# A change to a kernel

A Trainium2 kernel in raw Bass. Each change is traced through the code before it is run; then its result is given, and at the end why.

## The inputs

From the reference program:

~~~python
D_MODEL = 1024
BATCH = 1
SEQ = 256
DEPTH = 2
N_MIXERS = 2
HEAD_DIM = 64
N_HEADS = D_MODEL // HEAD_DIM
ATTN_WIDTH = N_HEADS * HEAD_DIM
ROPE_THETA = 10000.0
NORM_EPS = 1e-6
NSA_KV_HEADS = 2
NSA_GROUP = N_HEADS // NSA_KV_HEADS
NSA_KV_WIDTH = NSA_KV_HEADS * HEAD_DIM
NSA_BRANCHES = 3
CMP_LEN = 32
CMP_STRIDE = 16
CMP_HIDDEN = 256
SLC_LEN = 64
SLC_TOP = 16
WIN_LEN = 512
NSA_IN = ATTN_WIDTH + 6 * NSA_KV_WIDTH + ATTN_WIDTH + NSA_BRANCHES * N_HEADS
SLC_Q_BLOCK = 32
WIN_Q_BLOCK = 128
DIL_PATTERNS = ((128, 1), (512, 4), (2048, 16))
DIL_GROUP_HEADS = (N_HEADS - 2 * (N_HEADS // 3), N_HEADS // 3, N_HEADS // 3)
DIL_IN = 4 * ATTN_WIDTH
DIL_Q_BLOCK = 32
DEPTH_2 = 1
CONV_A_WIDTH = 512
CONV_A_K = 3
DN_HEADS = 8
DN_DK = 128
DN_DV = 128
DN_CONV_K = 5
CHUNK = 64
DN_QK = DN_HEADS * DN_DK
DN_VW = DN_HEADS * DN_DV
N_BRANCH = 2
D_FF = 2816
N_MOD = 9
EPS = 1e-6
IN_COLS = sum(SPLIT_SIZES)
SPLIT_OFFSETS = tuple(int(v) for v in np.cumsum(SPLIT_SIZES)[:-1])
def setup_inputs(seed=0):
    out = dict(first_inputs(seed))
    for name, value in second_inputs(seed + 1).items():
        if name != "x":
            out[name + "_2"] = value
    return out
def setup_inputs(seed=0):
    import zlib
    import numpy as np
    out = dict(_drawn_inputs(seed))
    spreads = {}
    factors = {'norm_g': 3.882,
     'ada_b': 3.415,
     'nsa_pe_k': 8.0,
     'nsa_pe_v': 7.076,
     'nsa_ck_w1': 3.04,
     'nsa_ck_w2': 2.987,
     'norm_ffn1_2': 5.51,
     'norm_mix_2': 2.919,
     'a_log_fwd_2': 2.958,
     'dn_norm_2': 63.535,
     'norm_ffn2_2': 21.918,
     'norm_final_2': 8.697}
    for name, (base, spread) in spreads.items():
        noise = np.random.default_rng([zlib.crc32(name.encode()), seed]).standard_normal(out[name].shape)
        drawn = base * np.exp(spread * noise) if base else spread * noise
        out[name] = jnp.asarray(drawn.astype(out[name].dtype))
    for name, factor in factors.items():
        out[name] = (out[name] * factor).astype(out[name].dtype)
    return out
~~~

## The kernel

This version passes the check below. Parts that the changes do not touch are left out, as marked.

~~~python
from contextlib import ExitStack
import numpy as np
import concourse.bass as bass
from concourse import mybir
P = 128
T = 256
TT = T // P
D = 1024
KC = D // P
NH, DH = 16, 64
G, HG = 2, 8
SCALE = DH ** -0.5
CMP_LEN, CMP_STRIDE, CMP_HIDDEN = 32, 16, 256
NCMP = (T - CMP_LEN) // CMP_STRIDE + 1
D_FF = 2816
FFN_OUTS = D_FF // 256
FC = D_FF // P
DN_HEADS, DN_D = 8, 128
CONV_A = 512
EPS = 1e-6
NEG = -1e30
FLOOR = -1e25
F32 = mybir.dt.float32
F32R = mybir.dt.float32r
ALU = mybir.AluOpType
ACT = mybir.ActivationFunctionType
AX = mybir.AxisListType.X
CHUNKS = 2
UNIT = 512 * CHUNKS
RING = 6
SPLIT = 4
POOL_STAGES = ()
SUMS = 4
TURN_IN_UNIT = 12
TURN_BEHIND = (16, 10, 4)
# ... lines 36 to 41 stand in the diff
def constants():
    p = np.arange(P)
    parts, where, at = [], {}, 0
    def add(name, a):
        nonlocal at
        a = np.asarray(a, np.float32).reshape(P, -1)
        parts.append(a)
        where[name] = (at, at + a.shape[1])
        at += a.shape[1]
    add("ident", np.eye(P))
    add("ones", np.ones((P, P)))
    add("minus_half", np.full((P, 1), -0.5))
    add("half", np.full((P, 1), 0.5))
    q = P + p[:, None]
    k = np.arange(T)[None, :]
    causal = k <= q
    add("mask_causal", np.where(causal, 0.0, NEG))
    add("mask_window", np.where(causal & (q - k <= 128), 0.0, NEG))
    add("mask_4", np.where(causal & ((q - k) % 4 == 0), 0.0, NEG))
    add("mask_16", np.where(causal & ((q - k) % 16 == 0), 0.0, NEG))
    t = p[:, None] + P * np.arange(TT)[None, :]
    cmp_end = CMP_STRIDE * np.arange(NCMP) + CMP_LEN - 1
    add("mask_cmp", np.where(cmp_end[None, None, :] <= t[:, :, None], 0.0, NEG))
    half = DH // 2
    inv = (np.float32(10000.0) ** (-np.arange(half, dtype=np.float32) / np.float32(half))).astype(np.float32)
    ang = (t.astype(np.float32)[:, :, None] * inv[None, None, :]).astype(np.float32)
    cos, sin = np.cos(ang), np.sin(ang)
    add("rope_cos", np.concatenate([cos, cos], -1))
    add("rope_sin", np.concatenate([-sin, sin], -1))
    add("head_block", np.where(p[:, None] // NCMP == np.arange(HG)[None, :], 1.0, 0.0))
    row, col = p[:, None] % HALF, np.arange(HALF)[None, :]
    add("ident_half", row == col)
    for lv in range(N_LEVELS):
        s = 1 << lv
        add(f"level_{lv}", (row // (2 * s) == col // (2 * s)) & (row // s != col // s))
    j, i = p[:, None], p[None, :]
    add("incl_fwd", np.where(j <= i, 0.0, NEG))
    add("incl_bwd", np.where(j >= i, 0.0, NEG))
    add("cum_fwd", j <= i)
# ... lines 81 to 87 left out
class Plan:
    def __init__(self, stages):
        self.units = []
        self.count = {"split": 0, "pe": 0, "ada": 0}
        self.outputs = {}
# ... lines 93 to 97 left out
        for kind, key, lots, freers in stages:
            first = len(self.units)
# ... lines 100 to 110 left out
            units = list(range(first, len(self.units)))
# ... lines 112 to 133 left out
        for stage, j, units in ((*key, units) for key, (_, units) in self.outputs.items()):
            for i, u in enumerate(units):
                if self.units[u][1] == "split":
                    on_pool = stage in POOL_STAGES and i % 2 and (stage, j) not in NORMED or (stage, j) in BESIDE
                    who = "pool" if on_pool else "dve"
                    self.rest_of[u] = who
        for u, (_, consumer, _) in enumerate(self.units):
# ... lines 141 to 145 left out
    def add_output(self, key, freers, last):
        pair = 3 if key in BESIDE else (1 + sum(p < 2 for p in self.pair)) % 2
# ... lines 148 to 170 left out
def first_stages(A):
# ... lines 172 to 179 left out
        src = (ada0, ada1, a2)[min(n // 6, 2)]
        c = 512 * (n - 6 * min(n // 6, 2))
        return ("ada", ("ada", n), column_units([(src, c, 512)], 512, KC), None)
    def gemm(stage, j, ap, c, n, freers, kc=KC):
# ... lines 184 to 186 left out
    s = [("ada_mix", order, [next(lots[n]) for n in order], None)]
# ... lines 188 to 200 left out
    s += [gemm("nsa_out", j, o, 512 * j, 512, gated) for j in range(2)]
    for j in range(6):
        s.append(gemm("dil", j, dw, 512 * j, 512, dve if j < 4 else act))
        if j:
            s.append(ada(11 + j))
    s.append(beside([(("dil", 6 + j), dw, 512 * (6 + j)) for j in range(2)], range(17, 19), 1))
    s += [gemm("dil_out", j, do, 512 * j, 512, gated) for j in range(2)]
# ... lines 208 to 247 left out
def left_order(last_block):
    names = [("norm0", 4), ("nsa_o", 4), ("norm1", 4), ("dil_o", 4)]
# ... lines 250 to 264 left out
def build(nc, A, const_ap, out, last_block=2):
    ctx = ExitStack()
    with ctx:
# ... lines 268 to 359 left out
        plan = Plan(stages)
# ... lines 361 to 367 left out
        def turn_count(name, b):
            i = TURN_AT[name, b]
            return sum(e == TURNS[i][2] for n, _, e in TURNS[:i + 1] if n == "norm0" or (n, 0) not in LEFT_AT)
# ... lines 371 to 406 left out
        def stream_ahead(who, stage, j, more=1):
# ... lines 408 to 410 left out
        def gemm(pe, stage, j, left, ready, n, kc_total=KC):
            for _ in gemm_steps(pe, stage, j, left, ready, n, kc_total):
                pass
        def gemm_steps(pe, stage, j, left, ready, n, kc_total=KC, by_tile=0, hi_first=False):
            o, units = plan.outputs[stage, j]
            first_use = ready not in lefts_used
            lefts_used.add(ready)
# ... lines 418 to 449 left out
            for part in span[:len(span) - by_tile]:
                if first_use:
                    await_left(pe, LEFT_AT[ready, (part[1] + part[2] - 1) // 2])
# ... lines 453 to 455 left out
            for tt in range(TT if by_tile else 0):
                for part in span[len(span) - by_tile:]:
                    if first_use:
                        await_left(pe, LEFT_AT[ready, 2 * tt + part[1] // 4])
# ... lines 460 to 476 left out
        def await_output(eng, stage, j, tt):
            o, units = plan.outputs[stage, j]
            for who in ("dve", "act"):
                if eng is ENG[who] and (stage, j) not in BESIDE and (tt or (stage, j) not in NORMED):
# ... lines 481 to 508 left out
        def await_turns_read(eng, name, banks):
            if (name, 0) in LEFT_AT and name != "norm0":
# ... lines 511 to 567 left out
        def ada_direct(pe, n, first, last):
            acc = bank[n][:, 0:16]
            for i, u in enumerate(plan.outputs["ada", n][1]):
                if not first <= i < last:
# ... lines 572 to 630 left out
        def norm0_pe(pe, banks=range(4)):
            pe.wait_ge(xn_ready["dve"], 1)
            pe.wait_ge(xn_ready["act"], 1)
            turn_tokens(pe, "norm0", lambda tt, c: xn[:, tt, c * P:(c + 1) * P], banks)
        def norm0_left_dve(dve):
            dve.wait_ge(mod_ready, 4)
            for b in range(6):
                if b < 4:
                    await_turn(dve, "norm0", b)
                    if b >= 2:
                        dve.wait_ge(left_lo, LEFT_AT["norm0", b - 2] + 1)
                    for h in range(2):
                        c = 2 * b + h
                        ins = dve.tensor_scalar(left_tmp[:, b % 2, h * T:(h + 1) * T],
                                                turn_bank("norm0", b)[:, h * T:(h + 1) * T],
                                                mod_scale[:, 0, c:c + 1], mod_shift[:, 0, c:c + 1], ALU.mult, ALU.add)
                    ins.then_inc(turn_read["dve"], 1)
                if 1 <= b < 5:
                    left_rest(dve, "norm0", b - 1, left_tmp[:, (b - 1) % 2, :], lhs_pair)
        def norm0_left_act(act):
            for b in range(4):
                act.wait_ge(turn_read["dve"], turn_count("norm0", b))
                left_round(act, left_tmp[:, b % 2, :], lhs_pair(b)[0])
        RESIDUALS = ("nsa_out", "dil_out", "ffn1_down", "mix_out", "ffn2_down")
        A_HALF, B_HALF = slice(0, 512), slice(512, D)
        def stat_at(layer, field, tt, gained=False):
# ... lines 657 to 695 left out
        def square(act, layer, tt, half, gained=False):
# ... lines 697 to 775 left out
        def norm_dve(dve, layer, link):
            last, first = plan.outputs[RESIDUALS[layer], 1][1], plan.outputs[NORMED[layer]][1]
# ... lines 778 to 784 left out
            stream_to("dve", first[1])
            split_left_dve(dve, layer, 1, 0)
            stream_to("dve", first[2])
            split_left_dve(dve, layer, 1, 1)
            stream_to("dve", first[3])
        def norm_act(act, layer):
            last, first = plan.outputs[RESIDUALS[layer], 1][1], plan.outputs[NORMED[layer]][1]
# ... lines 792 to 795 left out
            stream_to("act", first[0])
            shift_left_act(act, layer, 0, 0)
            stream_to("act", first[1])
            shift_left_act(act, layer, 0, 1)
            square_tile_act(act, layer, 1)
            stream_to("act", first[3])
# ... lines 802 to 808 left out
        def into_norm(pe, layer, left, ready, kc_total=KC):
            last = gemm_steps(pe, RESIDUALS[layer], 1, left, ready, 512, kc_total, by_tile=4)
            first = gemm_steps(pe, *NORMED[layer], from_lhs, f"norm{layer + 1}", 512, by_tile=4, hi_first=True)
            tile = 3 * KC
            for _ in range(6 * (kc_total - KC) + tile + TURN_BEHIND[0]):
                next(last)
            norm_turn(pe, layer, 0, 0)
            for _ in last:
                pass
            norm_turn(pe, layer, 0, 1)
            for _ in range(TURN_BEHIND[1]):
                next(first)
            norm_turn(pe, layer, 1, 0)
            for _ in range(TURN_BEHIND[2]):
                next(first)
            norm_turn(pe, layer, 1, 1)
            for _ in first:
                pass
# ... lines 827 to 844 left out
        nsa = Space()
# ... lines 846 to 850 left out
        z_act = nsa.take(TT, D)
# ... lines 852 to 860 left out
        nsa_o = q_plain
# ... lines 862 to 871 left out
        s_cmp = late.take(TT, NH, NCMP)
        p_cmp = late.take(TT, NH, NCMP)
        m_cmp, d_cmp, w_cmp = [late.take(TT, NH) for _ in range(3)]
        p_cmpT = late.take(TT, G, P)
        class Attention:
            def __init__(self, name, space, probsT, items):
                self.name, self.items, n = name, items, len(items)
                self.steps, self.groups = n // 2, n // HP
                self.masked = space.take(2, 3 * P)
                self.probs = space.take(2, 3 * P)
                self.probsT = probsT
                self.top = space.take(n, TT)
                self.bias = space.take(n, TT)
                self.den = space.take(n, TT)
                self.rden = space.take(self.groups, TT, HP)
                self.weight = space.take(self.groups, TT, HP)
                assert space.at <= nsa_rope_end
                self.scored = sem(name + "_scored")
                self.masked_done = sem(name + "_masked")
                self.bias_ready = sem(name + "_bias_ready")
                self.exp_done = sem(name + "_exp_done")
                self.probs_turned = sem(name + "_probs_turned")
                self.probsT_ready = [sem(name + "_probsT_act"), sem(name + "_probsT_dve")]
                self.pv_done = sem(name + "_pv_done")
                self.pv_read = sem(name + "_pv_read")
            def results(self, grp):
                free = bank[0] if grp == self.groups - 1 else bank[4 + grp % 2]
                return free.rearrange("p (t h d) -> p t h d", t=TT, h=HP)
            def pe(self, pe, products, n_products):
                n, done = len(self.items), 0
                for p in range(self.steps + 2):
                    for part in range(4):
                        if part == 0 and p < self.steps:
                            self.scores(pe, p)
                        j = 2 * p - 2 + part // 2
                        if part % 2 == 0 and 0 <= j < n:
                            self.turn_probs(pe, j)
                        if part % 2 == 1 and 0 <= j - 2 < n:
                            self.weigh_values(pe, j - 2)
# ... lines 911 to 918 stand in the diff
                    pe.wait_ge(self.masked_done, 2 * p)
                for i, (q, k, _, _) in enumerate(pair):
                    pe.matmul(bank[i][:, 0:P], q(0), k()[:, 0:P], start=True, stop=True)
                for i, (q, k, _, _) in enumerate(pair):
                    pe.matmul(bank[i][:, P:3 * P], q(1), k(), start=True, stop=True).then_inc(self.scored, 1)
            def turn_probs(self, pe, j):
                pe.wait_ge(self.exp_done, j + 1)
                if j >= 2:
                    pe.wait_ge(self.probsT_ready[j % 2], j // 2)
                for b in range(3):
                    mm = pe.transpose(bank[2 + j % 2][:, b * P:(b + 1) * P],
                                      self.probs[:, j % 2, b * P:(b + 1) * P], ident)
                mm.then_inc(self.probs_turned, 1)
            def weigh_values(self, pe, j):
                grp = j // HP
                pe.wait_ge(self.probsT_ready[j % 2], j // 2 + 1)
                if j % HP == 0 and grp >= 2:
                    pe.wait_ge(self.pv_read, grp - 1)
                v, pT = self.items[j][3], self.probsT[:, j % 4, :]
                o = self.results(grp)[:, :, j % HP, :]
                pe.matmul(o[:, 0, :], pT[:, 0:P], v(0), start=True, stop=True)
                pe.matmul(o[:, 1, :], pT[:, P:2 * P], v(0), start=True, stop=False)
                pe.matmul(o[:, 1, :], pT[:, 2 * P:3 * P], v(1), start=False, stop=True).then_inc(self.pv_done, 1)
            def dve(self, dve, link, weigh, beside, last_masked, first_half):
                n = len(self.items)
                for p in range(self.steps + 2):
                    if p < self.steps:
                        for i in (2 * p, 2 * p + 1):
                            self.mask(dve, i)
                        dve.wait_ge(self.masked_done, 2 * p + 2)
                        dve.tensor_scalar(self.bias[:, 2 * p:2 * p + 2, :], self.top[:, 2 * p:2 * p + 2, :], -SCALE, None,
                                          ALU.mult).then_inc(self.bias_ready, 1)
                        beside(2 * p)
                        if p == self.steps - 1:
                            last_masked()
                    if 0 <= 2 * p - 1 < n:
                        self.copy_turned(dve, 2 * p - 1)
                    if p == self.steps:
                        first_half()
# ... lines 958 to 975 left out
            def act(self, act, beside):
                for p in range(self.steps + 1):
                    if p < self.steps:
                        act.wait_ge(self.bias_ready, p + 1)
                        self.exps(act, 2 * p)
                    if p:
                        self.copy_turned(act, 2 * p - 2)
                    if p < self.steps:
                        self.exps(act, 2 * p + 1)
                        beside(p)
# ... lines 986 to 997 left out
        def beside_products(pe, stage, js, ready, pause):
            for i, j in enumerate(js):
                for _ in range(pause if i else 0):
                    yield
                yield from gemm_steps(pe, stage, j, from_lhs, ready, 512)
# ... lines 1003 to 1009 left out
        nsa_att = Attention("nsa_att", Space(0), nsa_probsT, [nsa_item(kT, v, g, h) for g in range(G)
# ... lines 1011 to 1021 left out
        ROPES = [("nsa", 2), ("nsa", 3), ("nsa", 0), ("nsa", 1), ("dil", 0), ("dil", 1), ("dil", 2), ("dil", 3)]
# ... lines 1023 to 1053 left out
        def nsa_dve(dve, link):
# ... lines 1055 to 1137 left out
            for i in range(4):
                tt, g = i // 2, i % 2
                dve.wait_ge(cmp_pv_done, i + 1)
                dve.tensor_tensor(nsa_o[:, tt, HG * g:HG * g + HG, :],
# ... lines 1142 to 1144 left out
            def weigh(grp):
                g, branch, h = grp // 4, 1 + grp // 2 % 2, HP * (grp % 2)
                nsa_att.reciprocal(dve, grp, link)
                gt = gates.rearrange("p t (h b) -> p t h b", b=3)[:, :, HG * g + h:HG * g + h + HP, branch]
                link(dve.tensor_tensor(nsa_att.weight[:, grp, :, :], nsa_att.rden[:, grp, :, :], gt, ALU.mult))
                dve.wait_ge(nsa_att.pv_done, HP * (grp + 1))
                if grp >= 2:
                    dve.wait_ge(o_added, grp - 1)
                weight = nsa_att.weight[:, grp, :, :].rearrange("p t (h o) -> p t h o", o=1)
                dve.tensor_tensor(o_part[:, grp % 2, :, :, :], nsa_att.results(grp),
                                  weight.broadcast_to([P, TT, HP, DH]), ALU.mult).then_inc(nsa_att.pv_read, 1)
            out_units = plan.outputs["nsa_out", 0][1]
            def gated(half):
                c = slice(512 * half, 512 * half + 512)
                await_z(dve, "nsa", half)
                o = nsa_o.rearrange("p t h d -> p t (h d)")[:, :, c]
                dve.tensor_tensor(o, o, z_act[:, :, c], ALU.mult).then_inc(o_ready, 1)
# ... lines 1162 to 1164 left out
            nsa_att.dve(dve, link, weigh, lambda i: ada_beside(8, i), lambda: None, first_half)
            last = nsa_att.groups - 1
            o = nsa_o[:, :, NH - HP:NH, :]
            dve.wait_ge(nsa_att.pv_read, last + 1)
            link(dve.tensor_tensor(o, o, o_part[:, last % 2, :, :, :], ALU.add))
            turned_left_dve(dve, "nsa_o", range(2))
# ... lines 1171 to 1174 left out
            turned_left_dve(dve, "nsa_o", range(2, 4))
            stream_ahead("dve", "nsa_out", 0)
# ... lines 1177 to 1179 left out
        def nsa_act(act):
            for tt in range(TT):
                await_output(act, "nsa", 2, tt)
                await_rotation(act, 2, tt)
                act.copy(v_slc[:, tt, :, :], gemm_bank("nsa", 2, tt)[:, 3 * P:4 * P].rearrange(
                    "p (g d) -> p g d", g=G)).then_inc(bank_free["act", tt], 1)
            for tt in range(TT):
                await_output(act, "nsa", 3, tt)
                await_rotation(act, 3, tt)
                act.copy(v_win[:, tt, :, :], gemm_bank("nsa", 3, tt)[:, P:2 * P].rearrange("p (g d) -> p g d", g=G))
                act.activation(gates[:, tt, :], gemm_bank("nsa", 3, tt)[:, 256:304],
                               ACT.Sigmoid).then_inc(bank_free["act", tt], 1)
            stream_ahead("act", "nsa", 0, 0)
            await_turn(act, "vc")
            b = turn_bank("vc")
            act.copy(vc_next[0:DH, :, :], b[0:DH, :].rearrange("p (g t) -> p g t", g=G))
            act.copy(vc_next[DH:P, :, 0:T - 1],
                     b[DH:P, :].rearrange("p (g t) -> p g t", g=G)[:, :, 1:T]).then_inc(turn_read["act"], 1)
            read_turns("act", "kw", lambda b: kwT.rearrange("p g t -> p (g t)"), [0])
            for j in range(2):
                stream_end["act"] = plan.outputs["ada", 7][1][-1]
                for tt in range(TT):
                    await_output(act, "nsa", j, tt)
                    await_rotation(act, j, tt)
                    act.copy(q_plain[:, tt, 8 * j:8 * j + 8, :], gemm_bank("nsa", j, tt).rearrange(
                        "p (h d) -> p h d", d=DH)).then_inc(bank_free["act", tt], 1)
            stream_end["act"] = None
            act.wait_ge(pe_units, plan.units[plan.outputs["cmp", 0][1][-1]][2] + 1)
            act.activation(hidden[0:G * NCMP, 0, :], bank[6][0:G * NCMP, 0:CMP_HIDDEN], ACT.Silu)
            act.wait_ge(pe_units, plan.units[plan.outputs["cmp", 1][1][-1]][2] + 1)
            act.activation(hidden[0:G * NCMP, 1, :], bank[7][0:G * NCMP, 0:CMP_HIDDEN],
                           ACT.Silu).then_inc(hidden_act, 1)
            stream_to("act", plan.outputs["nsa", 4][1][1])
            read_turns("act", "qp", lambda b: qpT[:, 2 * b:2 * b + 2, :].rearrange("p c t -> p (c t)"), range(4))
            read_turns("act", "qr", lambda b: qrT[:, 2 * b:2 * b + 2, :].rearrange("p c t -> p (c t)"), range(4))
            act.wait_ge(cmp_shifted, 1)
            act.activation(p_cmp, s_cmp, ACT.Exp, scale=SCALE).then_inc(cmp_exp, 1)
            if turn_reader("pc") == "act":
                n = HG * NCMP
# ... lines 1219 to 1227 stand in the diff
            if take:
                take_beside(act, stage, {"nsa": 4, "dil": 6}[stage], z)
            stream_to("act", units[min(unit, len(units) - 1)])
        def take_beside(act, stage, j, z):
            c = 512 * (j % 2)
            for tt in range(TT):
                await_output(act, stage, j, tt)
                act.copy(z[:, tt, c:c + 512], gemm_bank(stage, j, tt)[:, :]).then_inc(bank_free["act", tt], 1)
        def await_z(dve, stage, half):
            if half == 0:
                dve.wait_ge(z_silu, 1 if stage == "nsa" else 2)
                return
            for tt in range(TT):
# ... lines 1241 to 1256 stand in the diff
        def nsa_pool(pool):
            rope_add(pool, ("nsa", 2), lambda tt: [ks2[:, tt, :, 0, :], ks2[:, tt, :, 1, :]], G)
            rope_add(pool, ("nsa", 3), lambda tt: [kw2[:, tt, :, 0, :], kw2[:, tt, :, 1, :]], G)
            rope_add(pool, ("nsa", 0), lambda tt: [q_rope[:, tt, 0:8, :]], 8)
            stream_end["pool"] = plan.outputs["ada", 7][1][-1]
            rope_add(pool, ("nsa", 1), lambda tt: [q_rope[:, tt, 8:16, :]], 8)
            stream_end["pool"] = None
            units = BESIDE_UNITS["nsa"]
            for grp in range(nsa_att.groups - 1):
                stream_to("pool", units[min(grp + 2, len(units) - 1)])
                if grp == 0:
                    pool.wait_ge(cmp_pv_read, 4)
                pool.wait_ge(nsa_att.pv_read, grp + 1)
                h = HG * (grp // 4) + HP * (grp % 2)
                o = nsa_o[:, :, h:h + HP, :]
                if grp // 2 % 2:
                    pool.wait_ge(o_added, grp - 1)
                pool.tensor_tensor(o, o, o_part[:, grp % 2, :, :, :], ALU.add).then_inc(o_added, 1)
# ... lines 1275 to 1283 stand in the diff
            pe.wait_ge(o_ready, ready + 2)
            turn_tokens(pe, name, src, range(2, 4))
            for _ in steps:
                pass
        def nsa_pe(pe):
            def project(j, n=512):
                gemm(pe, "nsa", j, from_lhs, "norm0", n)
            project(2)
            ada_sum(pe, 4)
            project(3, 304)
            ada_sum(pe, 5)
            o2 = plan.outputs["nsa", 2][0]
            for tt in range(TT):
                pe.wait_ge(bank_free["dve", tt], plan.free_count("dve", tt, o2))
            for name, src in (("kc", kc2), ("vc", vc2), ("ks", ks2), ("kw", kw2)):
                if name == "ks":
                    pe.wait_ge(rope_done, 2)
                if name == "kw":
                    pe.wait_ge(rope_done, 4)
                turn(pe, name, 0, [(src[:, tt, g, :, :].rearrange("p a d -> p (a d)"), P, P, g * T + tt * P)
                                   for g in range(G) for tt in range(TT)])
            project(0)
            ada_sum(pe, 6)
            project(1)
            ada_sum(pe, 7)
            for kv in range(2):
                pe.wait_ge(blocks_ready, kv + 1)
                if kv == 0:
                    pe.wait_ge(mod_ready, 8)
                for u, unit in enumerate(plan.outputs["cmp", kv][1]):
                    await_unit(pe, unit)
                    for k in range(2 * CHUNKS):
                        j = 2 * CHUNKS * u + k
                        mm = pe.matmul(bank[6 + kv][0:G * NCMP, 0:CMP_HIDDEN],
                                       blocks[:, kv, j, :, :].rearrange("p g n -> p (g n)"),
                                       ring[:, unit % RING, k * 256:(k + 1) * 256], start=(j == 0), stop=(j == 15))
                    mm.then_inc(pe_units, 1)
            n = G * NCMP
            pe.wait_ge(hidden_act, 1)
            turn(pe, "hid", 0, [(hidden[0:n, kv, c * P:(c + 1) * P], n, P, (2 * kv + c) * n)
                                for kv in range(2) for c in range(2)])
            pe.wait_ge(w2_in, 48)
            await_turns_read(pe, "hid", [0])
            for c in range(2):
                pe.matmul(bank[6][:, 256:256 + n], w2k[:, c, :, :].rearrange("p a d -> p (a d)"), hidT[:, 0, c, :],
                          start=(c == 0), stop=(c == 1))
            for g in range(G):
                for c in range(2):
                    mm = pe.matmul(bank[7][0:HG * NCMP, 256 + g * DH:256 + (g + 1) * DH],
                                   hid_rep[:, c, g, :, :].rearrange("p h n -> p (h n)"), w2v[:, c, :],
                                   start=(c == 0), stop=(c == 1))
            mm.then_inc(cmp_kv_done, 1)
            pe.wait_ge(cmp_kv_read, 1)
            o1 = plan.outputs["nsa", 1][0]
            for tt in range(TT):
                pe.wait_ge(bank_free["act", tt], plan.free_count("act", tt, o1))
            turn_tokens(pe, "qp", lambda tt, c: q_plain[:, tt, 2 * c:2 * c + 2, :].rearrange("p h d -> p (h d)"), range(4))
            pe.wait_ge(rope_done, 8)
            turn_tokens(pe, "qr", lambda tt, c: q_rope[:, tt, 2 * c:2 * c + 2, :].rearrange("p h d -> p (h d)"), range(4))
            await_turns_read(pe, "qp", range(4))
            pe.wait_ge(mod_ready, 8)
            for tt in range(TT):
                for h in range(NH):
                    g = h // HG
                    at = (tt * HG + h // 2) * NCMP
                    mm = pe.matmul(bank[6 + h % 2][:, at:at + NCMP],
                                   qpT[head_rows(h), h // 2, tt * P:(tt + 1) * P],
                                   k_cmpT[head_rows(h), g * NCMP:(g + 1) * NCMP], start=True, stop=True)
            mm.then_inc(cmp_scored, 1)
            pe.wait_ge(cmp_exp, 1)
            turn(pe, "pc", 0, [(p_cmp[:, tt, HG * g:HG * g + HG, :].rearrange("p h n -> p (h n)"), P, HG * NCMP,
                                (2 * tt + g) * P) for tt in range(TT) for g in range(G)])
            await_turns_read(pe, "pc", [0])
            for i in range(4):
                tt, g = i // 2, i % 2
                if i >= 2:
                    pe.wait_ge(cmp_pv_read, i - 1)
                pe.matmul(bank[6 + i % 2][:, :], p_cmpT[0:HG * NCMP, tt, g, :],
                          v_blocks[0:HG * NCMP, g, :, :].rearrange("p h d -> p (h d)"),
                          start=True, stop=True).then_inc(cmp_pv_done, 1)
            await_turns_read(pe, "qr", range(4))
# ... lines 1365 to 1372 stand in the diff
        dil = Space(nsa_rope_end)
        dil_q, dil_k, dil_v = [dil.take(TT, NH, DH) for _ in range(3)]
        dil_z = dil.take(TT, D)
        dil_qT, dil_kT = dil.take(KC, T), dil.take(KC, T)
        dil_o = dil.take(TT, NH, DH)
        lse, lse_e = dil.take(TT, NH), dil.take(TT, NH)
        lse_top, lse_sum, alpha_den = [dil.take(TT) for _ in range(3)]
        alpha = dil.take(TT, 3)
        def dil_mask(h):
            kind = [m for a, b, m in DIL_MASK if a <= h < b][0]
            return C(f"mask_{kind}")
        def dil_item(h):
            return (lambda tt: dil_qT[head_rows(h), h // 2, tt * P:(tt + 1) * P],
                    lambda: dil_kT[head_rows(h), h // 2, :], dil_mask(h), lambda kt: dil_v[:, kt, h, :])
        dil_att = Attention("dil_att", Space(0), dil.take(4, 3 * P), [dil_item(h) for h in range(NH)])
        lse_shifted, lse_exp = sem("lse_shifted"), sem("lse_exp")
        def dil_dve(dve, link):
            for j in range(4):
                rope_parts(dve, ("dil", j), lambda tt: gemm_bank("dil", j, tt)[:, :], 8)
                if j:
                    ada_collect_up_to(11 + j)
            stream_ahead("dve", "dil", 4)
            read_turns("dve", "dil_q", lambda b: dil_qT[:, 2 * b:2 * b + 2, :].rearrange("p c t -> p (c t)"), range(4))
            stream_to("dve", plan.outputs["ada", 16][1][-1])
            read_turns("dve", "dil_k", lambda b: dil_kT[:, 2 * b:2 * b + 2, :].rearrange("p c t -> p (c t)"), range(4))
            ada_collect_up_to(17)
            def weigh(grp):
                dil_att.reciprocal(dve, grp, link)
                dve.wait_ge(dil_att.pv_done, HP * (grp + 1))
                weight = dil_att.rden[:, grp, :, :].rearrange("p t (h o) -> p t h o", o=1)
                dve.tensor_tensor(dil_o[:, :, HP * grp:HP * (grp + 1), :], dil_att.results(grp),
                                  weight.broadcast_to([P, TT, HP, DH]), ALU.mult).then_inc(dil_att.pv_read, 1)
            def shift_tops():
                tops = dil_att.top.rearrange("p h t -> p t h")
                link(dve.tensor_reduce(lse_top, tops, AX, ALU.max))
                dve.tensor_tensor(lse, tops, lse_top.rearrange("p (t o) -> p t o", o=1).broadcast_to([P, TT, NH]),
                                  ALU.subtract).then_inc(lse_shifted, 1)
            def group_weights():
                dve.wait_ge(dil_att.exp_done, NH)
                dve.wait_ge(lse_exp, 1)
                link(dve.tensor_tensor(lse_e, lse_e, dil_att.den.rearrange("p h t -> p t h"), ALU.mult))
                for i, (a, b, _) in enumerate(DIL_MASK):
                    ins = dve.tensor_reduce(alpha[:, :, i:i + 1], lse_e[:, :, a:b], AX, ALU.add)
                link(ins)
                for i, (a, b, _) in enumerate(DIL_MASK):
                    ins = dve.tensor_scalar(alpha[:, :, i:i + 1], alpha[:, :, i:i + 1], 1.0 / (b - a), None, ALU.mult)
                link(ins)
                link(dve.tensor_reduce(lse_sum, alpha, AX, ALU.add))
                link(dve.reciprocal(alpha_den, lse_sum))
                link(dve.tensor_scalar(alpha_den, alpha_den, float(len(DIL_MASK)), None, ALU.mult))
                link(dve.tensor_tensor(alpha, alpha, alpha_den.rearrange("p (t o) -> p t o", o=1).broadcast_to([P, TT, 3]),
                                       ALU.mult))
            def gated(half):
                await_z(dve, "dil", half)
                for tt in range(TT):
                    for i, (a, b, _) in enumerate(DIL_MASK):
                        a, b = max(a, 8 * half), min(b, 8 * half + 8)
                        if a < b:
                            o = dil_o[:, tt, a:b, :].rearrange("p h d -> p (h d)")
                            ins = dve.scalar_tensor_tensor(o, o, alpha[:, tt, i:i + 1], dil_z[:, tt, a * DH:b * DH],
                                                           ALU.mult, ALU.mult)
                ins.then_inc(o_ready, 1)
            out_units = plan.outputs["dil_out", 0][1]
            def first_half():
                group_weights()
                dve.wait_ge(dil_att.pv_read, 2)
                gated(0)
            dil_att.dve(dve, link, weigh, lambda i: ada_beside(17, i), shift_tops, first_half)
            dve.wait_ge(dil_att.pv_read, dil_att.groups)
            turned_left_dve(dve, "dil_o", range(2))
            stream_to("dve", out_units[0])
            gated(1)
            stream_to("dve", out_units[2])
            turned_left_dve(dve, "dil_o", range(2, 4))
            stream_ahead("dve", "dil_out", 0, 0)
        def dil_act(act):
            for j in (4, 5):
                for tt in range(TT):
                    await_output(act, "dil", j, tt)
                    act.copy(dil_v[:, tt, 8 * (j - 4):8 * (j - 4) + 8, :], gemm_bank("dil", j, tt).rearrange(
                        "p (h d) -> p h d", d=DH)).then_inc(bank_free["act", tt], 1)
                if j == 4:
# ... lines 1455 to 1465 stand in the diff
            stream_ahead("pool", "dil", 7, 0)
            residual_half_pool(pool, 1)
            rstd_pool(pool, 1)
        def dil_pe(pe):
            for j in range(6):
                if j:
                    gemm(pe, "dil", j, from_lhs, "norm1", 512)
                    ada_sum(pe, 11 + j)
                if j == 4:
                    pe.wait_ge(rope_done, 12)
                    turn_tokens(pe, "dil_q", lambda tt, c: dil_q[:, tt, 2 * c:2 * c + 2, :].rearrange("p h d -> p (h d)"), range(4))
                if j == 5:
                    pe.wait_ge(rope_done, 16)
                    turn_tokens(pe, "dil_k", lambda tt, c: dil_k[:, tt, 2 * c:2 * c + 2, :].rearrange("p h d -> p (h d)"), range(4))
            await_turns_read(pe, "dil_k", range(4))
# ... lines 1481 to 1488 stand in the diff
        first_gain, last_gain = dil_z[:, 0, :], gate_row[:, 1, :]
        GAINS = {1: (first_gain, 1, gained), 4: (last_gain, 2, result)}
        silu_done, h_ready = sem("silu_done"), sem("h_ready")
        ffn = Space(0)
        up_a, up_h = ffn.take(2, TT, 256), ffn.take(2, TT, 256)
        assert ffn.at <= UP_AT and UP_AT + 2 * FC * T <= ARENA
        def up_pair(b):
            return [u[:, 2 * b:2 * b + 2, :].rearrange("p c t -> p (c t)") for u in (up_hi, up_lo)]
        FFN_AT = {"ffn1": 0, "ffn2": 1}
        def ffn_dve(dve, name, layer, adas=()):
            base = 2 * FFN_OUTS * FFN_AT[name]
            for j in range(FFN_OUTS + 1):
                if j < FFN_OUTS:
                    stream_ahead("dve", name + "_up", j)
                    for tt in range(TT):
                        dve.wait_ge(silu_done, base + 2 * j + tt + 1)
                        if j >= 2:
                            await_turn(dve, name + "_h", j - 2)
                        dve.tensor_tensor(up_h[:, j % 2, tt, :], up_a[:, j % 2, tt, :],
                                          gemm_bank(name + "_up", j, tt)[:, 256:512],
                                          ALU.mult).then_inc(bank_free["dve", tt], 1)
                if 0 <= j - 1 < len(adas):
                    ada_collect_up_to(adas[j - 1] + 1)
                if j >= 1:
                    turned_left_dve(dve, name + "_h", [j - 1], up_pair)
            if adas:
                ada_collect_up_to(adas[-1] + 1)
            residual_half_dve(dve, layer)
        def ffn_act(act, name):
            for j in range(FFN_OUTS + 1):
                if j < FFN_OUTS:
                    for tt in range(TT):
                        await_output(act, name + "_up", j, tt)
                        act.activation(up_a[:, j % 2, tt, :], gemm_bank(name + "_up", j, tt)[:, 0:256],
                                       ACT.Silu).then_inc(silu_done, 1)
                if j >= 1:
                    turned_left_act(act, name + "_h", [j - 1], up_pair)
        def ffn_pe(pe, name, norm, adas=()):
            for j in range(FFN_OUTS + 1):
# ... lines 1528 to 1855 left out
        def mix_pe(pe):
# ... lines 1857 to 1863 left out
            for i in range(1, 7):
                steps = gemm_steps(pe, *PROJECTIONS[i], from_lhs, "norm3", GATE_W if i == 6 else 512)
                for _ in range(TURN_IN_UNIT):
                    next(steps)
                qkv_turns(i - 1)
                for _ in steps:
                    pass
# ... lines 1871 to 1925 left out
            for _ in range(24):
                next(steps)
            pe.wait_ge(d["y"], 2 * DN_HEADS)
            turn_tokens(pe, "y_b", lambda tt, c: y_b[:, tt, c, :], (2, 3))
            for _ in steps:
                pass
            steps = gemm_steps(pe, "b_out", 1, from_lhs, "y_b", 512)
            for _ in range(32):
                next(steps)
            pe.wait_ge(merged_ready, 2)
            turn_tokens(pe, "merged", lambda tt, c: sig[:, tt, 0, c * P:(c + 1) * P], (0, 1))
            for _ in steps:
                pass
            steps = gemm_steps(pe, "mix_out", 0, from_lhs, "merged", 512)
            for _ in range(24):
                next(steps)
            pe.wait_ge(merged_ready, 4)
            turn_tokens(pe, "merged", lambda tt, c: sig[:, tt, 0, c * P:(c + 1) * P], (2, 3))
            for _ in steps:
                pass
# ... lines 1946 to 1973 left out
        d_names = ["rows", "shifted", "decay", "products", "system", "mixed", "blocks", "level", "first", "first_turned",
# ... lines 1975 to 1996 left out
        def delta_pe(pe):
# ... lines 1998 to 2003 left out
            for r in range(ROUNDS):
# ... lines 2005 to 2013 left out
                for n, a in ORDER:
# ... lines 2015 to 2027 left out
                    mm.then_inc(d["products"], 1)
                for n, L in enumerate(lanes):
                    pe.wait_ge(d["first"], at_lane(r, n))
# ... lines 2031 to 2111 left out
        def delta_dve(dve, link):
# ... lines 2113 to 2115 left out
            for r in range(ROUNDS):
# ... lines 2117 to 2125 left out
                def system(n, a):
# ... lines 2127 to 2129 left out
                    dve.wait_ge(d["products"], at_head(r, n, a))
# ... lines 2131 to 2152 left out
                for n, L in enumerate(lanes):
                    dve.wait_ge(d["level"], masked_level(r, n, 0))
                    dve.tensor_tensor(L.Y, C("ident_half").rearrange("p (o i) -> p o i", o=1).broadcast_to([P, 8, HALF]),
                                      L.level[:, 0, :, :], ALU.subtract).then_inc(d["first"], 1)
                for s in range(1, LV + 1):
                    for n, L in enumerate(lanes):
# ... lines 2159 to 2163 left out
                        if s == 1:
                            dve.wait_ge(d["first"], at_lane(r, n))
# ... lines 2166 to 2259 left out
        def delta_pool(pool):
            for r in range(ROUNDS):
                for s in range(LV + 1):
                    for n, L in enumerate(lanes):
                        if s == 0:
                            pool.wait_ge(d["blocks"], at_lane(r, n))
                        if s == 2:
                            pool.wait_ge(d["first"], at_lane(r, n))
# ... lines 2268 to 2305 left out
        def second_pe(pe):
# ... lines 2307 to 2310 left out
            for _ in gemm_steps(pe, "ffn2_down", 1, from_up, "ffn2_h", 512, FC, by_tile=4):
                pass
# ... lines 2313 to 2434 left out
def turn_order(last_block):
    t = turns("norm0", 4, "dve") + turns("kc", 1, "dve") + turns("vc", 1, "act") + turns("ks", 1, "dve")
    t += turns("kw", 1, "act") + turns("hid", 1, "dve") + turns("qp", 4) + turns("qr", 4) + turns("pc", 1, "act")
    t += turns("nsa_o", 4, "dve") + turns("norm1", 4, "dve") + turns("dil_q", 4) + turns("dil_k", 4)
    t += turns("dil_o", 4, "dve")
# ... lines 2440 to 2462 left out
~~~

## The check

Each version is built for the chip and then run in the instruction-level simulator with its race detector on. The run must end, and the outputs must be finite and agree with the reference within bounds. A version can fail by a data race, a semaphore race, a deadlock, NaN or inf, wrong values, a read of memory that it has not written, or a refusal by the build. The simulator fills memory that was never written with NaN and refuses most reads of bytes that still belong to an earlier tile.

## Change 1, to the kernel above

~~~diff
--- before.py
+++ after.py
@@ -36,6 +36,7 @@
 NORMED = (("dil", 0), ("ffn1_up", 0), ("qkv", 0), ("ffn2_up", 0))
 BESIDE = (("nsa", 4), ("nsa", 5), ("dil", 6), ("dil", 7))
 HP = 4
+BEHIND = 20
 DIL_MASK = ((0, 6, "window"), (6, 11, 4), (11, 16, 16))
 N_LEVELS = 6
 HALF = P // 2
@@ -911,8 +912,6 @@
                         while done * 4 * self.steps < n_products * (4 * p + part + 1) and done < n_products:
                             next(products)
                             done += 1
-                for _ in products:
-                    pass
             def scores(self, pe, p):
                 pair = [self.items[2 * p + i] for i in range(2)]
                 if p:
@@ -1219,9 +1218,9 @@
                 await_turn(act, "pc")
                 act.copy(p_cmpT.rearrange("p t g q -> p (t g q)")[0:n, :],
                          turn_bank("pc")[0:n, :]).then_inc(turn_read["act"], 1)
-            nsa_att.act(act, lambda p: beside_act(act, "nsa", p // 2 + 1, p == 7, z_act))
+            nsa_att.act(act, lambda p: beside_act(act, "nsa", p // 2 + 1, p == 9, z_act))
             silu_z(act, "nsa", z_act)
-            rounded_halves_act(act, "nsa_o", plan.outputs["nsa_out", 0][1])
+            rounded_halves_act(act, "nsa_o", plan.outputs["nsa_out", 0][1], "nsa", z_act)
         BESIDE_UNITS = {stage: [u for s, j in BESIDE if s == stage for u in plan.outputs[s, j][1]] for stage in ("nsa", "dil")}
         def beside_act(act, stage, unit, take, z):
             units = BESIDE_UNITS[stage]
@@ -1241,16 +1240,19 @@
                 last = [key for key in BESIDE if key[0] == stage][-1]
                 dve.wait_ge(bank_free["act", tt], plan.free_count("act", tt, plan.outputs[last][0]))
         def silu_z(act, stage, z):
-            first, second = [(s, j) for s, j in BESIDE if s == stage]
+            first = [(s, j) for s, j in BESIDE if s == stage][0]
             for tt in range(TT):
                 act.wait_ge(bank_free["act", tt], plan.free_count("act", tt, plan.outputs[first][0]))
             act.activation(z[:, :, 0:512], z[:, :, 0:512], ACT.Silu).then_inc(z_silu, 1)
+        def silu_z_rest(act, stage, z):
+            second = [(s, j) for s, j in BESIDE if s == stage][1]
             for tt in range(TT):
                 await_tile(act, *second, tt)
                 act.activation(z[:, tt, 512:D], gemm_bank(*second, tt)[:, :], ACT.Silu).then_inc(bank_free["act", tt], 1)
-        def rounded_halves_act(act, name, units):
+        def rounded_halves_act(act, name, units, stage, z):
             stream_to("act", units[1])
             turned_left_act(act, name, range(2))
+            silu_z_rest(act, stage, z)
             stream_to("act", units[2])
             turned_left_act(act, name, range(2, 4))
             stream_to("act", units[3])
@@ -1275,9 +1277,13 @@
             stream_to("pool", units[-1])
             residual_half_pool(pool, 0)
             rstd_pool(pool, 0)
-        def by_halves(pe, stage, name, ready, src):
+        def by_halves(pe, stage, name, ready, src, products):
+            for _ in range(8):
+                next(products)
             pe.wait_ge(o_ready, ready + 1)
             turn_tokens(pe, name, src, range(2))
+            for _ in products:
+                pass
             steps = gemm_steps(pe, stage, 0, from_lhs, name, 512)
             for _ in range(16):
                 next(steps)
@@ -1365,8 +1371,10 @@
             await_banks(pe, "nsa", 0)
             await_banks(pe, "nsa", 1)
             pe.wait_ge(cmp_pv_read, 4)
-            nsa_att.pe(pe, beside_products(pe, "nsa", (4, 5), "norm0", 6), 102)
-            by_halves(pe, "nsa_out", "nsa_o", 0, lambda tt, c: nsa_o[:, tt, 2 * c:2 * c + 2, :].rearrange("p h d -> p (h d)"))
+            products = beside_products(pe, "nsa", (4, 5), "norm0", 6)
+            nsa_att.pe(pe, products, 102 - BEHIND)
+            by_halves(pe, "nsa_out", "nsa_o", 0, lambda tt, c: nsa_o[:, tt, 2 * c:2 * c + 2, :].rearrange("p h d -> p (h d)"),
+                      products)
             for n in range(8, 12):
                 ada_sum(pe, n)
             into_norm(pe, 0, from_lhs, "nsa_o")
@@ -1455,11 +1463,11 @@
                     read_turns("act", "dil_q", lambda b: dil_qT[:, 2 * b:2 * b + 2, :].rearrange("p c t -> p (c t)"), range(4))
                 if j == 5:
                     read_turns("act", "dil_k", lambda b: dil_kT[:, 2 * b:2 * b + 2, :].rearrange("p c t -> p (c t)"), range(4))
-            dil_att.act(act, lambda p: beside_act(act, "dil", p + 2, p == 3, dil_z))
+            dil_att.act(act, lambda p: beside_act(act, "dil", p + 2, p == 4, dil_z))
             act.wait_ge(lse_shifted, 1)
             act.activation(lse_e, lse, ACT.Exp, scale=SCALE).then_inc(lse_exp, 1)
             silu_z(act, "dil", dil_z)
-            rounded_halves_act(act, "dil_o", plan.outputs["dil_out", 0][1])
+            rounded_halves_act(act, "dil_o", plan.outputs["dil_out", 0][1], "dil", dil_z)
         def dil_pool(pool):
             for j, d in enumerate((dil_q, dil_q, dil_k, dil_k)):
                 rope_add(pool, ("dil", j), lambda tt: [d[:, tt, 8 * (j % 2):8 * (j % 2) + 8, :]], 8)
@@ -1481,8 +1489,10 @@
             pe.wait_ge(mod_ready, 17)
             await_banks(pe, "dil", 4)
             await_banks(pe, "dil", 5)
-            dil_att.pe(pe, beside_products(pe, "dil", (6, 7), "norm1", 12), 108)
-            by_halves(pe, "dil_out", "dil_o", 2, lambda tt, c: dil_o[:, tt, 2 * c:2 * c + 2, :].rearrange("p h d -> p (h d)"))
+            products = beside_products(pe, "dil", (6, 7), "norm1", 12)
+            dil_att.pe(pe, products, 108 - BEHIND)
+            by_halves(pe, "dil_out", "dil_o", 2, lambda tt, c: dil_o[:, tt, 2 * c:2 * c + 2, :].rearrange("p h d -> p (h d)"),
+                      products)
             into_norm(pe, 1, from_lhs, "dil_o")
         gained = dil_q.rearrange("p t h d -> p t (h d)")
         result = Space(UP_AT + 2 * FC * T).take(TT, D)
~~~

### Trace

1. Hunks in order.
 - `BEHIND = 20` is new.
 - `Attention.pe` loses its `for _ in products: pass` drain.
 - In `nsa_act` the take of ("nsa",4) into `z_act` moves from p == 7 to p == 9, and `rounded_halves_act` gets the stage and z.
 - `silu_z` keeps columns 0:512. The new `silu_z_rest` reads the second beside output's banks, writes z[512:D] and increments `bank_free["act"]`. It runs between the two halves of `turned_left_act`.
 - `by_halves` runs 8 products, waits `o_ready`, turns banks 0 and 1, drains the products, then starts the output gemm.
 - `nsa_pe` passes 102 - 20 = 82 and `dil_pe` passes 108 - 20 = 88. The dil take moves from p == 3 to p == 4.

2. How many steps does a beside generator hold? `into_norm` uses `tile = 3 * KC` = 24 steps per token tile with `by_tile=4`, and 6 steps per extra chunk. A 512-wide output over KC = 8 is therefore 48 steps, in four units of two chunks, 12 steps each. Two outputs plus 6 pauses give 102 (nsa); plus 12 pauses give 108 (dil). These are the old constants, so the count is confirmed. The loop's last trip stops at exactly 82 or 88, leaving 20 steps. `by_halves` takes 8, so 12 remain, and `next` cannot run out.

3. Do the last 12 steps read `lhs` while the next left operand is being written? This is the sharp question. The products use `from_lhs` with "norm0", and "nsa_o" is also consumed through `from_lhs`. Before the change, every product preceded the turns on PE, so a finished turn implied finished reads. Now the last 12 steps follow turns 0 and 1, and `turned_left_act(act, name, range(2))` may run beside them.
 - nsa: 82 + 8 = 90 steps, less 48 and 6, is 36 of the second output, i.e. three full units.
 - dil: 88 + 8 = 96, less 48 and 12, is 36 again.
 - The remaining unit covers chunks 6 and 7. `LEFT_AT[ready, (part[1] + part[2] - 1) // 2]` maps parts to left index by two chunks, and `norm0_left_dve` uses `c = 2 * b + h`, so b = 0 and 1 are chunks 0 to 3.
 The write set is chunks 0 to 3 and the read set chunks 6 and 7. Even a yield placed one step off would leave only chunk 5 to be read late. Chunks 4 to 7 are written only after turns 2 and 3, which PE issues after `for _ in products: pass`; the TensorE page states that matmuls start and complete in program order. The operand is safe provided the left-out body of `gemm_steps` walks the units in order, which the `span` loop shows.

4. Can the turns land in the beside banks while their accumulation is open? Scores use banks 0 and 1, `turn_probs` 2 and 3, results 4 and 5 (the last group bank 0), and `pair = 3` puts the beside outputs in 6 and 7. The definition of `turn_bank` is left out. In the passing code `await_turns_read(pe, "qr", range(4))` comes only after the compressed scores and `cmp_pv` have written banks 6 and 7, so those turns stay off 6 and 7. Sending the last group to `bank[0]` likewise clears 4 and 5 for turns. The old code also turned "nsa_o" 0 and 1 with no printed wait for the second beside output to be evacuated. The printed evidence points to 4 and 5; a start flag there clears bits only in its own bank.

5. Does ACT at p == 9 find ("nsa",4) finished, without a cycle? PE runs while done * 64 < 82 * (4p + part + 1). At p = 9, part 0: 82 * 37 = 3034 > 47 * 64 = 3008, so step 48 is issued there, after `scores(9)` and `turn_probs(16)`. Those need exp_done 17, which ACT gives on its p = 8 trip. ACT blocks in `take_beside` only after `exps(19)`, so no cycle. The second output, waiting for the freed bank, starts at step 55: 82 * 43 > 54 * 64, i.e. p = 10, part 2, behind ACT's p = 9.
 dil: 88 * 18 = 1584 > 47 * 32, so step 48 falls in p = 4, part 1, after `turn_probs(6)` and `weigh_values(4)`. The latter needs the third even copy, which ACT makes at p = 3. The second output starts at step 61: 88 * 22 > 60 * 32, p = 5, part 1. Fine.

6. Does the slower product rate stall weight preparation? With SPLIT = 4, unit k would wait for PE to finish unit k - 4.
 - nsa, ACT at p prepares p // 2 + 1. Unit 5 at p = 8 needs 24 steps (p = 4); unit 6 at p = 10 needs 36 (p = 7); unit 7 at p = 12 needs 48 (p = 9).
 - dil, ACT prepares p + 2. Unit 5 at p = 3 needs 24 steps (p = 2); unit 6 at p = 4 needs 36 (p = 3); unit 7 at p = 5 needs 48 (p = 4).
 - Pool reaches unit 7 at group 5, after `pv_read` 5, beyond p = 9.
 All are met by earlier PE trips.

7. Does the tail close a ring of waits? PE: 8 products, `o_ready`, turns, 12 products. `o_ready` needs `z_silu`, which ACT raises in `silu_z` from its own copies, and `gated(0)`. ACT then runs `stream_to("act", units[1])`, the second unit after the last beside unit L; its split slot needs L - 2, finished at step 24 of the second output, before the turns. `turned_left_act` needs turns 0 and 1 and the DVE, never unit L. `silu_z_rest` waits for L, which PE reaches unconditionally after the turns. If `turned_left` itself waits on L, PE still does not wait on ACT there. DVE `gated(1)` waits for the rest of z, after `turned_left_dve(range(2))`. The body of nsa's `first_half` is left out; dil's holds no weight preparation.

8. Are the new accesses legal and ordered? `silu_z_rest` is the old Silu from PSUM to SBUF, preceded by `await_tile`. Increments on `bank_free["act"]` keep their order, first output then second, both on ACT. `await_z` half 1 still waits for the full count before reading z[512:D]. `o_ready` + 2 follows `gated(1)`, so later uses of banks 6 and 7 stay behind ACT's reads. `silu_z` drops the name `second`, which it no longer uses. Callers of `by_halves`, `silu_z` and `rounded_halves_act` all match the new signatures.

9. Weighing: the riskiest new access is the late read of `lhs` chunks 6 and 7 beside writes of chunks 0 to 3. It is closed by `for _ in range(8): next(products)` leaving exactly one unit, with `turn_tokens(pe, name, src, range(2))` limited to the first half. The bank map and `gemm_steps` are partly unseen, which leaves some doubt. The forecast is a pass.

Verdict before the run: it passes the check (chance of passing: 86 in 100).

### Result

The version passed the check. It also gave the right result on a Trainium2 chip.

## Why change 1 passed

A near version deadlocked:

~~~text
DeadlockException: Deadlock detected!
simulate(): machine quiescent with 10 timeline(s) still parked — deadlock:
  Core 0: ACT waits for PE, PE waits for ACT.
  Core 0: ACT is stuck at I-1217 (TensorCopy, kernel.py:1234): parts_used (Sem111) is 19 and must be >= 20. PE I-7393 (Matmult, kernel.py:444) would add 1, but comes 4 instructions after I-7389, where PE is stuck; 268 more instructions would add to it.
  Core 0: PE is stuck at I-7389 (EventSemaphore, just before kernel.py:928): nsa_att_exp_done (Sem158) is 16 and must be >= 17. ACT I-1221 (Activation, kernel.py:991) would add 1, but comes 3 instructions after I-1217, where ACT is stuck; 15 more instructions would add to it.
[cut]
~~~

From that version to this one:

~~~diff
--- before.py
+++ after.py
@@ -1219,5 +1219,5 @@
                 act.copy(p_cmpT.rearrange("p t g q -> p (t g q)")[0:n, :],
                          turn_bank("pc")[0:n, :]).then_inc(turn_read["act"], 1)
-            nsa_att.act(act, lambda p: beside_act(act, "nsa", p // 2 + 1, p == 7, z_act))
+            nsa_att.act(act, lambda p: beside_act(act, "nsa", p // 2 + 1, p == 9, z_act))
             silu_z(act, "nsa", z_act)
             rounded_halves_act(act, "nsa_o", plan.outputs["nsa_out", 0][1], "nsa", z_act)
@@ -1464,5 +1464,5 @@
                 if j == 5:
                     read_turns("act", "dil_k", lambda b: dil_kT[:, 2 * b:2 * b + 2, :].rearrange("p c t -> p (c t)"), range(4))
-            dil_att.act(act, lambda p: beside_act(act, "dil", p + 2, p == 3, dil_z))
+            dil_att.act(act, lambda p: beside_act(act, "dil", p + 2, p == 4, dil_z))
             act.wait_ge(lse_shifted, 1)
             act.activation(lse_e, lse, ACT.Exp, scale=SCALE).then_inc(lse_exp, 1)
~~~

The easiest break was the moved copy of ("nsa", 4) into `z_act`. `nsa_att.pe(pe, products, 102 - BEHIND)` paces 82 steps instead of 102. By the code's rule `done * 4 * self.steps < n_products * (4 * p + part + 1)`, with 16 steps in the nsa attention, the 48th step is issued where 82·37 = 3034 > 47·64 = 3008, at p = 9, part 0. At pace 102 it came at p = 7, part 1, where the old `p == 7` could be met.

On that trip PE first runs `turn_probs(16)`, which waits for `exp_done` 17. ACT supplies it with `exps(16)` on its p = 8 trip.

The near version's `p == 7` halts ACT just after `exps(15)`, so the message reads `exp_done` 16 with 17 needed. ACT's TensorCopy waits for `parts_used` 20 at 19, and PE's I-7393, which would add the last one, comes 4 instructions after the stuck I-7389: likely past the three transposes of `turn_probs(16)`.

With `p == 9`, ACT blocks only after `exps(19)`, so PE passes the wait and issues step 48. The count is the code's; the message names the cycle. p == 8 would also follow `exps(17)` (not run).

The trace in hindsight. The forecast was right. Step 5 decided it: step 48 at p = 9, part 0, behind `exp_done` 17, is the edge the near version's message shows. Step 6 is false at "unit 6 at p = 10 needs 36 (p = 7)": 82·28 = 2296 > 35·64 = 2240 while 82·27 = 2214 is not, so step 36 falls at p = 6, part 3; the conclusion stands.

Step 3's left-operand map for "nsa_o", step 4's turn banks and step 6's slot distance taken from SPLIT = 4 rested on left-out lines. The pass shows that they broke nothing in this run; it does not prove the guessed maps.

To carry over. When products interleaved with attention are paced more slowly, recount the trip on which the last step of an output is issued, and check that the engine waiting for that output has already given every semaphore value PE needs earlier in that trip.
